# A change to a kernel

A Trainium2 kernel in raw Bass. Each change is traced through the code before it is run; then its result is given, and at the end why.

## The inputs

From the reference program:

~~~python
D_MODEL = 1024
BATCH = 1
SEQ = 512
DEPTH = 2
DEC_BATCH = 8
DEC_SEQ = 4
PAST_LEN = 4096
PAGE_SIZE = 128
HEAD_SIZE = 64
N_HEADS = D_MODEL // HEAD_SIZE
D_RWKV = N_HEADS * HEAD_SIZE
D_CONV = D_MODEL // 2
CONV_WIDTH = 31
LORA_DECAY = 64
LORA_ICLR = 64
LORA_GATE = 128
D_FF = 2816
SHIFT_W = 3 * D_RWKV + LORA_DECAY + LORA_ICLR + LORA_GATE
IN_W = SHIFT_W + 2 * D_CONV + 2 * D_MODEL
NORM_EPS = 1e-6
GN_EPS = 64e-5
LN_EPS = 1e-5
kernel_name = "rwkv7_conformer_conv_gated_hybrid_step"
_drawn_inputs = setup_inputs
def setup_inputs(seed: int = 0) -> dict:
    key = jax.random.key(seed)
    ks = iter(jax.random.split(key, 40))
    nrm = lambda shape, s: jax.random.normal(next(ks), shape, jnp.float32) * s
    gain = lambda shape: 1.0 + nrm(shape, 0.02)
    L, D, F, DA, DC = DEPTH, D_MODEL, D_FF, D_RWKV, D_CONV
    w0_base = jnp.linspace(-6.0, -1.0, DA, dtype=jnp.float32)
    return {
        'x_prompt': nrm((BATCH, SEQ, D), 1.0),
        'x_sample': nrm((DEC_BATCH, DEC_SEQ, D), 1.0),
        'state_wkv': nrm((L, DEC_BATCH, N_HEADS, HEAD_SIZE, HEAD_SIZE), 0.3),
        'state_shift': nrm((L, DEC_BATCH, D), 1.0),
        'state_conv': nrm((L, DEC_BATCH, CONV_WIDTH - 1, DC), 0.5),
        'ffn1_norm': gain((L, D)),
        'ffn1_w_gate': nrm((L, D, F), D ** -0.5),
        'ffn1_w_up': nrm((L, D, F), D ** -0.5),
        'ffn1_w_down': nrm((L, F, D), F ** -0.5),
        'mix_norm': gain((L, D)),
        'w_in': nrm((L, D, IN_W), D ** -0.5),
        'mu': jax.random.uniform(next(ks), (L, SHIFT_W), jnp.float32),
        'w0': w0_base[None, :] + nrm((L, DA), 0.1),
        'w_decay_up': nrm((L, LORA_DECAY, DA), 0.5 * LORA_DECAY ** -0.5),
        'a0': nrm((L, DA), 0.1),
        'w_iclr_up': nrm((L, LORA_ICLR, DA), 0.5 * LORA_ICLR ** -0.5),
        'w_gate_up': nrm((L, LORA_GATE, DA), LORA_GATE ** -0.5),
        'k_k': 0.85 + nrm((L, DA), 0.02),
        'k_a': gain((L, DA)),
        'r_k': nrm((L, N_HEADS, HEAD_SIZE), 0.1),
        'ln_x_g': gain((L, DA)),
        'ln_x_b': nrm((L, DA), 0.02),
        'conv_w': nrm((L, CONV_WIDTH, DC), CONV_WIDTH ** -0.5),
        'conv_b': nrm((L, DC), 0.02),
        'conv_ln_g': gain((L, DC)),
        'conv_ln_b': nrm((L, DC), 0.02),
        'w_conv_out': nrm((L, DC, D), DC ** -0.5),
        'w_out': nrm((L, D, D), D ** -0.5),
        'ffn2_norm': gain((L, D)),
        'ffn2_w_gate': nrm((L, D, F), D ** -0.5),
        'ffn2_w_up': nrm((L, D, F), D ** -0.5),
        'ffn2_w_down': nrm((L, F, D), F ** -0.5),
        'final_norm': gain((D,)),
    }
def setup_inputs(seed=0):
    import zlib
    import numpy as np
    out = dict(_drawn_inputs(seed))
    spreads = {}
    factors = {'ffn1_norm': 3.51,
     'ln_x_g': 30.956,
     'ln_x_b': 29.409,
     'conv_b': 3.168,
     'conv_ln_g': 20.618,
     'conv_ln_b': 20.585,
     'ffn2_norm': 5.147,
     'final_norm': 7.484,
     'r_k': 2.758}
    for name, (base, spread) in spreads.items():
        noise = np.random.default_rng([zlib.crc32(name.encode()), seed]).standard_normal(out[name].shape)
        drawn = base * np.exp(spread * noise) if base else spread * noise
        out[name] = __import__('jax').numpy.asarray(drawn.astype(out[name].dtype))
    for name, factor in factors.items():
        out[name] = (out[name] * factor).astype(out[name].dtype)
    return out
~~~

## The kernel

This version passes the check below. Parts that the changes do not touch are left out, as marked.

~~~python
from contextlib import ExitStack
import numpy as np
import concourse.bass as bass
# ... lines 4 to 9 stand in the diff
D = 1024
KT = D // 128
TP = 512
NB, NT = 8, 4
TS = NB * NT
T = TP + TS
TH = T + NB
N = 64
NH = D // N
DFF = 2816
FT = DFF // 128
DC = 512
CT = DC // 128
CW = 31
HIST = CW - 1
C = 64
NC = TP // C
PAIRS = NH // 2
LEVELS = 6
# ... lines 29 to 39 left out
Q_FFN1 = 0
Q_LORA = Q_FFN1 + FT
Q_CONV = Q_LORA + 1
Q_PAIR = Q_CONV + CT
Q_LATE = Q_PAIR + 2 * PAIRS
Q_OUT = Q_LATE + KT
Q_FFN2 = Q_OUT + KT // 2
Q_ALL = Q_FFN2 + FT
# ... lines 48 to 51 left out
class Steps:
    def __init__(self, sem, units, names, credit=2):
        self.sem, self.units, self.names, self.credit = sem, units, list(names), credit
    def after(self, l, unit, name):
        n = len(self.names)
        return (l * self.units + unit + self.credit) * n + self.names.index(name) + 1
def build(nc, xt, par, fnorm, shf, cs, s_in, wr, wpa, wpb, wl, wd, consts,
          y_out, wkvp_out, shift_out, convp_out, wkvs_out, convs_out):
    ctx = ExitStack()
    with ctx:
        def sb(name, shape):
            return ctx.enter_context(nc.sbuf_tensor(name, shape, F32))
        def sem(name):
            return ctx.enter_context(nc.semaphore(name))
# ... lines 66 to 73 stand in the diff
        shf_sb = sb("shf_sb", [128, L, KT, NB])
# ... lines 75 to 80 stand in the diff
        mask8 = K[:, K_MASK:K_MASK + 128]
        lev = K[:, K_LEV:K_LEV + LEVELS * C].rearrange("p (l t) -> p l t", l=LEVELS)
        i64 = K[:, K_I64:K_I64 + C]
        scan_keep = K[:, K_SCAN:K_SCAN + TP]
        eps_norm, eps_gn, eps_ln = (K[:, K_EPS + i:K_EPS + i + 1] for i in range(3))
        def P(name, i=0):
            return par_sb[:, bass.ds(COL[name] + i, 1)]
        class Take:
            def __init__(self, start):
                self.at = start
            def __call__(self, *dims):
                n = int(np.prod(dims))
                v = arena[:, self.at:self.at + n]
                self.at += n
                assert self.at <= 36896, self.at
                if len(dims) == 1:
                    return v
                names = "abcd"[:len(dims)]
# ... lines 99 to 107 stand in the diff
        UP = take(CT, HIST + TP)
        US = take(CT, NB, HIST + NT)
        DW = take(CT, T)
        SQT = take(PAIRS, 6, TS)
        SX = take(PAIRS, 3, TS)
        shared = take.at
        Y3 = take(3, TH + 1)
        D3 = take(3, T)
        LW, A, CC, PP, KQ, KK, KP, T1 = (take(T) for _ in range(8))
        GT, GA, GG, BON = take(T), take(T), take(T), take(T)
        PEND = take(NC)
        BK, BKH, ZV, AR, BKT, W = (take(NC, 128) for _ in range(6))
        GM = take(2, NC, 128)
        ML = [take(2, NC, C) for _ in range(2)]
        U, XI, AS = (take(2, NC // 2, C) for _ in range(3))
# ... lines 123 to 125 left out
        take = Take(shared)
        SS, M1, M2 = take(N, N), take(N, N), take(N, N)
        QA, QB = take(D), take(D)
        QT = take(6, NT, N)
        SA, SY, YT = take(N), take(NT, N), take(D)
        YF, YD, YR = take(PAIRS, TS), take(PAIRS, TS), take(PAIRS, TS)
        GB, OB = [take(T) for _ in range(2)], [take(T) for _ in range(2)]
        LQ = [D3[:, 0], D3[:, 1], KK, KP]
        CG = [KK, KP]
        def slots(x):
            return x.rearrange("p (e q) (s t) -> p e (q s) t", q=2, s=2)
        def tokens(x):
            return x[:, 0:TP].rearrange("p (e q t) -> p e q t", q=2, t=C)
        def bank2(s, n):
            return PS[:, 2 * s:2 * s + 2, 0:n]
        def two(a):
            return a.rearrange("p (a b) -> p a b", a=2)
        const_load, par_load, x_load = sem("const_load"), sem("par_load"), sem("x_load")
        ring_load = [sem(f"ring_load{i}") for i in range(2)]
        d_load = [sem(f"d_load{i}") for i in range(2)]
        mix_load, s_load = sem("mix_load"), sem("s_load")
        out_done, conv_out_done = sem("out_done"), sem("conv_out_done")
        q_put, q_got, y_put, y_got, s_out = (sem(n) for n in ("q_put", "q_got", "y_put", "y_got", "s_out"))
        gemm = Steps(sem("gemm_done"), 2 * Q_ALL, ["tile"], 4)
        xdone = Steps(sem("x_updated"), 3, [f"m{m}" for m in range(KT)], 1)
        norm_a = Steps(sem("norm_act"), 3, [f"sq{k}" for k in range(KT)] + ["rt"])
# ... lines 152 to 157 stand in the diff
        lora_a = Steps(sem("lora_act"), 1, ["y0", "y1", "tanh", "xa", "sg"])
        lora_g = Steps(sem("lora_pool"), 1, [f"d{i}{j}" for i in range(2) for j in range(3)])
        lora_v = Steps(sem("lora_dve"), 1, ["x0", "x1"])
        glu_a = Steps(sem("glu_act"), CT, ["sig"])
        glu_v = Steps(sem("glu_dve"), CT, ["u0", "u1", "us"])
        tap_v = Steps(sem("conv_tap"), CW, [f"{s}{c}" for c in range(CT) for s in "ps"])
        cln_p = Steps(sem("conv_ln_pe"), 1, ["mean", "var"])
        cln_a = Steps(sem("conv_ln_act"), 1, [f"sq{c}" for c in range(CT)] + ["rt"] + [f"out{c}" for c in range(CT)])
        cln_v = Steps(sem("conv_ln_dve"), 1, [f"dc{c}" for c in range(CT)] + ["ri"] + [f"n{c}" for c in range(CT)])
        fp = Steps(sem("front_pe"), PAIRS, ["kk", "dec", "gate", "icl", "g0", "tb", "g1", "tz", "bon"])
        fa = Steps(sem("front_act"), PAIRS, ["y0", "sqk", "rtk", "y1", "lw", "y2", "gt", "a", "p", "ip",
                                             "pw", "zv", "ga", "tb", "tz"])
        fg = Steps(sem("front_pool"), PAIRS, [f"d{i}{j}" for i in range(3) for j in range(3)]
                   + ["s_kk", "s_r", "s_v", "s_kp", "s_b", "s_gt", "s_ga"])
        fv = Steps(sem("front_dve"), PAIRS, ["x0", "inv0", "inv", "kk", "x1", "c", "x2", "t1", "kp", "b",
                                             "bk_b", "bk_k", "pend", "ar_a", "ar_0", "ar_r", "hat", "rk",
                                             "g0", "g1", "bon", "gg"])
        bon_g = Steps(sem("bonus_pool"), PAIRS, ["s"])
        hp = Steps(sem("head_norm_pe"), PAIRS, ["mean", "var"])
        ha = Steps(sem("head_norm_act"), PAIRS, ["sq", "rt"])
        hv = Steps(sem("head_norm_dve"), PAIRS, ["dc", "ri", "gn", "gnb", "ob", "z"])
        bp = Steps(sem("back_pe"), PAIRS, ["x0"] + [f"{s}{i}" for i in range(1, LEVELS) for s in "azt"][:-1]
                   + [f"{s}_{c}" for c in range(NC) for s in ("x", "sa", "s", "y")])
        bg = Steps(sem("back_pool"), PAIRS, [f"ml{i}" for i in range(1, LEVELS)])
        bv = Steps(sem("back_dve"), PAIRS,
                   ["m0l", "m0", "u0"] + [f"{s}{i}" for i in range(1, LEVELS) for s in "ux"][:-1]
                   + [f"{s}_{c}" for c in range(NC) for s in ("sa", "sl", "sh")])
        ba = Steps(sem("back_act"), PAIRS, ["x0"] + [f"a{i}" for i in range(1, LEVELS)]
                   + [f"{s}_{c}" for c in range(NC) for s in ("xs", "y")])
        late_a = Steps(sem("late_act"), KT, ["gb"])
        late_v = Steps(sem("late_dve"), KT, ["ob", "zp", "zs"])
        zero_g = Steps(sem("zeros_pool"), 1, ["y", "up", "zv", "s0"])
        sp_p = Steps(sem("sample_pe"), 1, ["tq0", "tq1", "ty", "mean", "var"])
        sp_a = Steps(sem("sample_act"), 1, ["qa", "qb", "yf", "sq", "rt"])
        SCAN = ["m", "sa", "u", "o", "v", "y", "r"]
        sp_v = Steps(sem("sample_dve"), NT, SCAN)
        sp_g = Steps(sem("sample_pool"), NT, ["sw", "vk"])
# ... lines 195 to 203 stand in the diff
            for s in ALL_STEPS[which]:
                eng.sem_inc(s.sem, len(s.names) * s.credit)
        def alone(eng):
            eng.sem_inc(waits_met, 1)
        def tile_after(l, q, half):
# ... lines 209 to 215 stand in the diff
            sp.dma_start(K[:, :], consts).then_inc(const_load, 16)
            sp.dma_start(X[:, :, :], xt).then_inc(x_load, 16)
            sp.dma_start(fn_sb[:, :], fnorm).then_inc(const_load, 16)
# ... lines 219 to 230 stand in the diff
                    for b in range(2):
# ... lines 232 to 244 stand in the diff
                ffn_loads(l, 0, Q_FFN1, 0)
                load_ring(l, Q_LORA, 0, wr_at(l, Q_LORA))
                sp.wait_ge(xdone.sem, xdone.after(l, 0, f"m{KT - 1}"))
                sp.dma_start(US.rearrange("p a b c -> p (a b c)"),
                             cs[bass.ds(l, 1)].rearrange("a p n -> p (a n)")).then_inc(mix_load, 16)
                with sp.Fori(0, CT // 2) as j:
                    for b in range(2):
                        load_ring(l, Q_CONV + b, j, wr_at(l, Q_CONV + b + 2 * j))
                sp.wait_ge(zero_g.sem, zero_g.after(l, 0, "zv"))
                sp.wait_ge(glu_v.sem, glu_v.after(l, CT - 1, "us"))
# ... lines 255 to 269 left out
                for i in range(6):
                    if i == 4:
                        sp.wait_ge(sp_a.sem, sp_a.after(l, 0, "qb"))
                    rows = QA[TS * i:TS * i + TS] if i < 4 else QB[TS * (i - 4):TS * (i - 4) + TS]
# ... lines 274 to 303 left out
        def _(pool):
# ... lines 305 to 357 left out
            def scan_step(l, t):
                pool.wait_ge(sp_v.sem, sp_v.after(l, t, "m"))
                pool.tensor_tensor(SS, SS, QT[:, 0, bass.ds(t, 1), :].broadcast_to([128, N, N]), ALU.mult
                                   ).then_inc(sp_g.sem, 1)
                pool.wait_ge(sp_v.sem, sp_v.after(l, t - 1, "v"))
# ... lines 363 to 369 stand in the diff
                pool.memset(UP[:, :, 0:HIST], 0.0).then_inc(zero_g.sem, 1)
                pool.memset(slots(ZV)[:, :, 0:4:3, :], 0.0).then_inc(zero_g.sem, 1)
                pool.memset(S0, 0.0).then_inc(zero_g.sem, 1)
                for i in range(2):
                    pool.wait_ge(lora_a.sem, lora_a.after(l, 0, f"y{i}"))
                    pool.wait_ge(zero_g.sem, zero_g.after(l, 0, "y"))
                    diff(l, lora_g, 0, i, Y3[:, i, :], D3[:, i, :])
                first_pair(l)
                with pool.Fori(0, PAIRS - 1) as p:
                    step_of_pairs(l, p)
                last_pair(l)
                pool.wait_ge(q_got, l * NB * 16 + NB * 16)
# ... lines 382 to 387 stand in the diff
            def tile(out, w, rhs, n, kt=KT):
                for half in range(2):
                    for k in range(kt):
                        last = pe.matmul(out[:, half, :], w[:, k, :], rhs[:, k, half * n:half * n + n],
                                         start=(k == 0), stop=(k == kt - 1))
                return last
            def norm(l, i):
                pe.wait_ge(xdone.sem, xdone.after(l, i - 1, "m4"))
                for k in range(KT):
                    pe.wait_ge(norm_a.sem, norm_a.after(l, i, f"sq{k}"))
                    for half in range(2):
# ... lines 399 to 421 stand in the diff
                pe.wait_ge(ring_load[Q_LORA % 2], ring_value(l, Q_LORA))
                for i in range(2):
                    tile(bank2(i, TH // 2), ring[Q_LORA % 2][:, i], H, TH // 2).then_inc(gemm.sem, 1)
            def conv_in(l):
                alone(pe)
                with pe.Fori(0, CT // 2) as j:
                    for b in range(2):
                        q = Q_CONV + b
                        pe.wait_ge(ring_load[q % 2], ring_value(l, q, j))
                        if b == 0:
                            pe.wait_ge(lora_a.sem, lora_a.after(l, 0, "y1"))
                        pe.wait_ge(glu_v.sem, glu_v.after(l, 2 * j + b - 2, "us"))
                        tile(bank2(2 * b, T // 2), ring[q % 2][:, 0], H, T // 2).then_inc(gemm.sem, 1)
                        pe.wait_ge(glu_a.sem, glu_a.after(l, 2 * j + b - 2, "sig"))
                        tile(bank2(2 * b + 1, T // 2), ring[q % 2][:, 1], H, T // 2).then_inc(gemm.sem, 1)
            def over_channels(l, steps, name, slot, x):
                for c in range(CT):
                    pe.wait_ge(steps.sem, steps.after(l, *name(c)))
                    for half in range(2):
                        last = pe.matmul(bank2(slot, T // 2)[:, half, :], ones, x(c)[:, half * T // 2:half * T // 2 + T // 2],
                                         start=(c == 0), stop=(c == CT - 1), skip_group_check=True)
                last.then_inc(cln_p.sem, 1)
            def conv_mean(l):
                over_channels(l, tap_v, lambda c: (CW - 1, f"s{c}"), 0, lambda c: DW[:, c, :])
            def conv_var(l):
                over_channels(l, cln_a, lambda c: (0, f"sq{c}"), 1, lambda c: LQ[c])
            def wide(out, w, rhs):
                for half in range(2):
                    last = pe.matmul(out[:, half, :], w, rhs[:, half * T // 2:half * T // 2 + T // 2],
                                     start=True, stop=True)
                return last
            F0, F1 = (bank2(i, TH // 2) for i in range(2))
            G0, G1 = (bank2(i, T // 2) for i in range(2))
            def part(l, p, i, k0, k1):
                q = Q_PAIR + i // 2
                out, n = ((F0, TH // 2), (F1, TH // 2), (F0, TH // 2), (G0, T // 2))[i]
                if k0 == 0:
                    if i % 2 == 0:
                        pe.wait_ge(ring_load[q % 2], ring_value(l, q, p))
                    if i == 0:
                        pe.wait_ge(fv.sem, fv.after(l, p - 1, "g1"))
                    elif i == 1:
                        pe.wait_ge(fa.sem, fa.after(l, p - 1, "tb"))
                        pe.wait_ge(ha.sem, ha.after(l, p - 2, "rt"))
                    elif i == 2:
                        pe.wait_ge(fa.sem, fa.after(l, p, "rtk"))
                    else:
                        pe.wait_ge(fa.sem, fa.after(l, p, "a"))
                for k in range(k0, k1):
                    for half in range(2):
                        last = pe.matmul(out[:, half, :], ring[q % 2][:, i % 2, k, :], H[:, k, half * n:half * n + n],
                                         start=(k == 0), stop=(k == KT - 1), skip_group_check=True)
                if k1 == KT:
                    last.then_inc(gemm.sem, 1)
            def low_rank(l, p, name):
                q = (Q_PAIR + 1) % 2
                if name == "dec":
                    pe.wait_ge(ring_load[q], ring_value(l, Q_PAIR + 1, p))
                    pe.wait_ge(fa.sem, fa.after(l, p, "y1"))
                    wide(G1, ring_mem[q][0:64, 2 * D:2 * D + 128], xwa[0:64]).then_inc(fp.sem, 1)
                elif name == "gate":
                    pe.wait_ge(fa.sem, fa.after(l, p, "lw"))
                    wide(G1, ring_mem[q][:, 2 * D + 128:2 * D + 256], sg).then_inc(fp.sem, 1)
                else:
                    pe.wait_ge(fa.sem, fa.after(l, p, "y2"))
                    wide(G0, ring_mem[q][64:128, 2 * D:2 * D + 128], xwa[64:128]).then_inc(fp.sem, 1)
            def key_norm(l, p):
                pe.wait_ge(fv.sem, fv.after(l, p - 1, "bon"))
                pe.wait_ge(fa.sem, fa.after(l, p, "sqk"))
# ... lines 491 to 494 left out
            def gram(l, p, h):
                base = 6 - 6 * h
                for c in range(NC):
                    r = slice(64 * h, 64 * h + 64)
                    last = pe.matmul(PS[:, base + c // 4, (c % 4) * 128:(c % 4) * 128 + 128], BK[r, c, :], AR[r, c, :],
                                     start=True, stop=True)
                last.then_inc(fp.sem, 1)
            def token_major(base, x):
                for c in range(NC):
                    last = pe.transpose(PS[:, base + c // 4, (c % 4) * 128:(c % 4) * 128 + 128], x[:, c, :], ident)
# ... lines 505 to 531 left out
            def blocks(bank, w, x):
                for h in range(2):
                    for e in range(NC // 2):
                        for q in range(2):
                            r = slice(64 * q, 64 * q + 64)
                            at = (h * (NC // 2) + e) * C
                            last = pe.matmul(PS[r, bank, at:at + C], w[r, h, e if w.shape[2] < NC else 2 * e + q, :],
# ... lines 539 to 561 left out
            def chunk(l, p, c, fill):
# ... lines 563 to 589 left out
                for h in range(2):
                    last = pe.matmul(PS[64 * h:64 * h + 64, 7, 0:C], W[:, c, h * N:h * N + N], GM[:, h, c, C:2 * C],
# ... lines 592 to 594 left out
            def step_of_pairs(l, p, first=False):
                n = p + 1
                def rows(i):
# ... lines 598 to 603 left out
                def fill_level(i, s):
# ... lines 605 to 607 left out
                    if i < 4:
                        at = 3 * i - 1
# ... lines 610 to 624 left out
                def fill_chunk(c, s):
                    at = 3 * c + s
# ... lines 627 to 661 left out
            def late(l):
# ... lines 663 to 665 left out
                for g, rows in ((0, 128), (1, 64)):
                    if g == 1:
                        pe.wait_ge(ha.sem, ha.after(l, PAIRS - 1, "rt"))
                        alone(pe)
                    for p in range(PAIRS):
                        last = pe.transpose(PS[0:rows, 2 * g + p // 4, (p % 4) * 128:(p % 4) * 128 + 128],
                                            SQT[:, p, 4 * g:4 * g + rows // TS, :].rearrange("p a t -> p (a t)"), ident)
                    last.then_inc(sp_p.sem, 1)
                pe.wait_ge(cln_a.sem, cln_a.after(l, 0, f"out{CT - 1}"))
                pe.wait_ge(sp_a.sem, sp_a.after(l, 0, "qb"))
                pe.wait_ge(hv.sem, hv.after(l, PAIRS - 1, "z"))
                alone(pe)
                with pe.Fori(0, KT // 2) as j:
                    for b in range(2):
                        q = Q_LATE + b
                        pe.wait_ge(ring_load[q % 2], ring_value(l, q, j))
                        pe.wait_ge(late_a.sem, late_a.after(l, 2 * j + b - 2, "gb"))
                        tile(bank2(2 * b, T // 2), ring[q % 2][:, 0], H, T // 2).then_inc(gemm.sem, 1)
                        pe.wait_ge(late_v.sem, late_v.after(l, 2 * j + b - 2, "ob"))
                        tile(bank2(2 * b + 1, T // 2), ring[q % 2][:, 1], DW, T // 2, CT).then_inc(gemm.sem, 1)
                pe.wait_ge(y_got, l * NB * 16 + NB * 16)
                pe.wait_ge(late_a.sem, late_a.after(l, KT - 1, "gb"))
                pe.wait_ge(late_v.sem, late_v.after(l, KT - 1, "ob"))
                alone(pe)
                for p in range(PAIRS):
                    last = pe.transpose(PS[:, 0, p * TS:(p + 1) * TS], YT[0:TS, p * 128:(p + 1) * 128], ident[0:TS, 0:TS])
                last.then_inc(sp_p.sem, 1)
                pe.wait_ge(sp_a.sem, sp_a.after(l, 0, "yf"))
                pe.matmul(PS[:, 2, 0:PAIRS * TS], blk, YF.rearrange("p a t -> p (a t)"), start=True, stop=True
                          ).then_inc(sp_p.sem, 1)
                pe.wait_ge(sp_a.sem, sp_a.after(l, 0, "sq"))
                pe.matmul(PS[:, 4, 0:PAIRS * TS], blk, YR.rearrange("p a t -> p (a t)"), start=True, stop=True
                          ).then_inc(sp_p.sem, 1)
            def mix_out(l):
                pe.wait_ge(spo_v.sem, spo_v.after(l, 0, "z"))
                alone(pe)
                with pe.Fori(0, KT // 4) as j:
                    for b in range(4):
                        q = Q_OUT + b // 2
                        pe.wait_ge(ring_load[q % 2], ring_value(l, q, j))
                        pe.wait_ge(xdone.sem, xdone.after(l, 1, "m0") + 4 * j + b - 4)
                        tile(bank2(b, T // 2), ring[q % 2][:, b % 2], Z, T // 2).then_inc(gemm.sem, 1)
            pe.wait_ge(const_load, 48)
            with pe.Fori(0, L) as l:
                norm(l, 0)
                ffn(l, 0, Q_FFN1)
                norm(l, 1)
                lora(l)
                conv_in(l)
                pe.wait_ge(lora_a.sem, lora_a.after(l, 0, "sg"))
                pe.wait_ge(glu_v.sem, glu_v.after(l, CT - 1, "us"))
# ... lines 717 to 726 left out
                ffn(l, 1, Q_FFN2)
            norm(L, 0)
        @block.scalar
        def _(act):
            grant(act, "act")
            def norm(l, i):
# ... lines 733 to 748 stand in the diff
                    act.activation(two(Y3[:, i, 1:1 + TH]), bank2(i, TH // 2), ACT.Copy).then_inc(lora_a.sem, 1)
                act.wait_ge(lora_v.sem, lora_v.after(l, 0, "x0"))
                act.activation(xwa[0:64], D3[0:64, 0, :], ACT.Tanh).then_inc(lora_a.sem, 1)
                act.activation(xwa[64:128], D3[64:128, 0, :], ACT.Copy).then_inc(lora_a.sem, 1)
                act.wait_ge(lora_v.sem, lora_v.after(l, 0, "x1"))
                act.activation(sg, D3[:, 1, :], ACT.Sigmoid).then_inc(lora_a.sem, 1)
            def glu(l):
                alone(act)
                with act.Fori(0, CT // 2) as j:
                    for b in range(2):
                        act.wait_ge(gemm.sem, tile_after(l, Q_CONV + b + 2 * j, 1))
# ... lines 760 to 791 left out
                act.wait_ge(fp.sem, fp.after(l, p, "gate"))
# ... lines 793 to 921 left out
            with act.Fori(0, L) as l:
# ... lines 923 to 929 left out
                alone(act)
                with act.Fori(1, PAIRS - 1) as p:
                    step_of_pairs(l, p)
                last_pair(l)
                late(l)
                norm(l, 2)
                ffn(l, 1, Q_FFN2)
            norm(L, 0)
# ... lines 938 to 970 stand in the diff
                    stt(D3[:, i, :], D3[:, i, :], P("mu", 24 + i), Y3[:, i, 1:1 + T], ALU.mult, ALU.add
                        ).then_inc(lora_v.sem, 1)
            def glu(l):
                dve.wait_ge(zero_g.sem, zero_g.after(l, 0, "up"))
                dve.wait_ge(mix_load, l * 16 + 16)
                alone(dve)
                h = T // 2
                with dve.Fori(0, CT // 2) as j:
# ... lines 979 to 1082 left out
                    dve.wait_ge(bv.sem, bv.after(l, p, "m0"))
# ... lines 1084 to 1315 left out
    wr, wpa, wpb, wl, wd = [], [], [], [], []
# ... lines 1317 to 1366 left out
~~~

## The check

Each version is built for the chip and then run in the instruction-level simulator with its race detector on. The run must end, and the outputs must be finite and agree with the reference within bounds. A version can fail by a data race, a semaphore race, a deadlock, NaN or inf, wrong values, a read of memory that it has not written, or a refusal by the build. The simulator fills memory that was never written with NaN and refuses most reads of bytes that still belong to an earlier tile.

## Change 1, to the kernel above

~~~diff
--- before.py
+++ after.py
@@ -4,6 +4,7 @@
 import concourse.mybir as mybir
 from concourse.alu_op_type import AluOpType as ALU
 F32 = mybir.dt.float32
+F32R = mybir.dt.float32r
 ACT = mybir.ActivationFunctionType
 AX = mybir.AxisListType
 L = 2
@@ -66,8 +67,15 @@
         scr_q = nc.dram_tensor("scr_q", [6 * TS, D], F32).ap()
         scr_y = nc.dram_tensor("scr_y", [NB * NH, NT * N], F32).ap()
         X = sb("X", [128, KT, T])
+        def shared_names(*tensors):
+            with ExitStack() as names:
+                return [names.enter_context(nc.sbuf_tensor(n, s, *(dt or (F32R,)))) for n, s, *dt in tensors]
+        H_hi, = shared_names(("H_hi", [128, KT, TH]))
         H = sb("H", [128, KT, TH])
-        ring_mem = [sb(f"ring{i}", [128, 2 * D + 256]) for i in range(2)]
+        ring_mem, W_lo = [], []
+        for i in range(2):
+            W_lo += shared_names((f"W_lo{i}", [128, 2, KT, 128]))
+            ring_mem.append(sb(f"ring{i}", [128, 2 * D + 256]))
         ring = [r[:, 0:2 * D].rearrange("p (a k m) -> p a k m", a=2, k=KT) for r in ring_mem]
         par_sb = sb("par_sb", [128, NPAR])
         fn_sb = sb("fn_sb", [128, KT])
@@ -75,6 +83,14 @@
         sho = sb("sho", [128, L, KT, 1 + NB])
         K = sb("K", [128, K_ALL])
         NR = sb("NR", [128, T])
+        mid_hi, mid_lo, H_lo, W_hi0, W_hi1 = shared_names(
+            ("mid_hi", [128, FT, T]), ("mid_lo", [128, FT, T]), ("H_lo", [128, KT, T]),
+            ("W_hi0", [128, 2, KT, 128]), ("W_hi1", [128, 2, KT, 128]))
+        W_hi = [W_hi0, W_hi1]
+        (_, D_lo1, D_hi0, D_hi1, gated, D_lo0) = shared_names(
+            ("mids", [128, 2 * FT * T]), ("D_lo1", [128, FT, 128]), ("D_hi0", [128, FT, 128]),
+            ("D_hi1", [128, FT, 128]), ("gated", [128, 2, T], F32), ("D_lo0", [128, FT, 128]))
+        D_hi, D_lo = [D_hi0, D_hi1], [D_lo0, D_lo1]
         arena = sb("arena", [128, 36896])
         PS = ctx.enter_context(nc.psum_tensor("PS", [128, 8, 512], F32))
         ident, ones, blk = (K[:, a:a + 128] for a in (K_ID, K_ONE, K_BLK))
@@ -99,9 +115,13 @@
                 return v.rearrange(f"p ({' '.join(names)}) -> p {' '.join(names)}",
                                    **{k: d for k, d in zip(names, dims)})
         take = Take(0)
-        mid = take(FT, T)
-        dring = [take(FT, 128) for _ in range(2)]
-        gsil = [take(T) for _ in range(2)]
+        take(2 * FT * T)
+        H_raw = Take(take.at)(KT, T)
+        d1 = take(FT, 128)
+        take(2 * FT * 128)
+        take(2 * T)
+        gsil = [gated[:, i, :] for i in range(2)]
+        dring = [take(FT, 128), d1]
         take = Take(0)
         Z = take(KT, T)
         xwa, sg = take(T), take(T)
@@ -152,6 +172,15 @@
         norm_p = Steps(sem("norm_pe"), 3, ["ss"])
         norm_v = Steps(sem("norm_dve"), 3, ["ri"] + [f"h{k}" for k in range(KT)])
         prev_v = Steps(sem("shift_dve"), 1, ["prev", "out0", "out1"])
+        hhi_a = Steps(sem("h_hi_act"), 2, [f"k{k}" for k in range(KT)])
+        hlo_g = Steps(sem("h_lo_pool"), 2, [f"k{k}" for k in range(3)])
+        hlo_v = Steps(sem("h_lo_dve"), 2, [f"k{k}" for k in range(3, KT)])
+        whi_a = Steps(sem("w_hi_act"), 2 * FT, ["gate", "up"])
+        wlo_v = Steps(sem("w_lo_dve"), 2 * FT, ["gate", "up"])
+        mhi_a = Steps(sem("mid_hi_act"), 2 * FT, ["hi"])
+        mlo_v = Steps(sem("mid_lo_dve"), 2 * FT, ["lo"])
+        dhi_a = Steps(sem("d_hi_act"), 2 * KT, ["p0", "p1"])
+        dlo_v = Steps(sem("d_lo_dve"), 2 * KT, ["p0", "p1"])
         silu_a = Steps(sem("ffn_silu"), 2 * FT, ["silu"])
         mul_v = Steps(sem("ffn_mul"), 2 * FT, ["mul"])
         down_p = Steps(sem("down_pe"), 2 * KT, ["down"])
@@ -195,9 +224,9 @@
         spo_v = Steps(sem("sample_out"), 1, ["dc", "ri", "gn", "g", "b", "ob", "og", "oa", "z"])
         ALL_STEPS = {
             "pe": [gemm, norm_p, down_p, cln_p, fp, bp, hp, sp_p],
-            "act": [norm_a, silu_a, lora_a, glu_a, cln_a, fa, ba, ha, late_a, sp_a],
-            "dve": [xdone, norm_v, prev_v, mul_v, lora_v, glu_v, tap_v, cln_v, fv, bv, hv, late_v, sp_v, spo_v],
-            "pool": [lora_g, fg, bg, bon_g, sp_g, zero_g],
+            "act": [norm_a, hhi_a, whi_a, mhi_a, dhi_a, silu_a, lora_a, glu_a, cln_a, fa, ba, ha, late_a, sp_a],
+            "dve": [xdone, norm_v, hlo_v, wlo_v, mlo_v, dlo_v, prev_v, mul_v, lora_v, glu_v, tap_v, cln_v, fv, bv, hv, late_v, sp_v, spo_v],
+            "pool": [hlo_g, lora_g, fg, bg, bon_g, sp_g, zero_g],
         }
         waits_met = sem("waits_met")
         def grant(eng, which):
@@ -209,7 +238,8 @@
             return gemm.after(l, 2 * q + half, "tile")
         RING_N = [(Q_ALL - i + 1) // 2 for i in range(2)]
         def ring_value(l, q0, j=0):
-            return (l * RING_N[q0 % 2] + q0 // 2 + j + 1) * 16
+            return (l * RING_N[q0 % 2] + q0 // 2 + j + 1) * 32
+        HALF = FT // 2
         block = ctx.enter_context(nc.Block())
         @block.sync
         def _(sp):
@@ -219,12 +249,18 @@
             sp.dma_start(shf_sb[:, :, :, :], shf).then_inc(const_load, 16)
             def load_ring(l, q0, j, src):
                 q = q0 + 2 * j
-                sp.wait_ge(gemm.sem, tile_after(l, q - 2, 1))
-                sp.dma_start(ring_mem[q0 % 2][:, 0:src.shape[-1]], src).then_inc(ring_load[q0 % 2], 16)
+                n = src.shape[-1]
+                for half, cols in enumerate((slice(0, D), slice(D, n))):
+                    sp.wait_ge(gemm.sem, tile_after(l, q - 2, half))
+                    sp.dma_start(ring_mem[q0 % 2][:, cols], src[:, cols]).then_inc(ring_load[q0 % 2], 16)
             def row(w, i):
                 return w[bass.ds(i, 1)].rearrange("a p n -> p (a n)")
             def wr_at(l, i):
                 return row(wr, l * WR_ALL + i)
+            def load_down(l, f, b, j):
+                sp.dma_start(dring[b].rearrange("p k m -> p (k m)"),
+                             wd[bass.ds(l * 2 * KT + f * KT + 2 * j + b, 1)].rearrange("a p n -> p (a n)")
+                             ).then_inc(d_load[b], 16)
             def ffn_loads(l, f, q0, i0):
                 alone(sp)
                 with sp.Fori(0, FT // 2) as j:
@@ -232,13 +268,17 @@
                         load_ring(l, q0 + b, j, wr_at(l, i0 + b + 2 * j))
                 if f == 1:
                     sp.wait_ge(xdone.sem, xdone.after(l, 1, f"m{KT - 1}"))
+                for b in range(2):
+                    if b == 0:
+                        sp.wait_ge(down_p.sem, down_p.after(l, f * KT - 2, "down"))
+                    else:
+                        sp.wait_ge(gemm.sem, tile_after(l, q0 + FT - 1, 1))
+                    load_down(l, f, b, 0)
                 alone(sp)
-                with sp.Fori(0, KT // 2) as j:
+                with sp.Fori(1, KT // 2) as j:
                     for b in range(2):
                         sp.wait_ge(down_p.sem, down_p.after(l, f * KT + 2 * j + b - 2, "down"))
-                        sp.dma_start(dring[b].rearrange("p k m -> p (k m)"),
-                                     wd[bass.ds(l * 2 * KT + f * KT + 2 * j + b, 1)].rearrange("a p n -> p (a n)")
-                                     ).then_inc(d_load[b], 16)
+                        load_down(l, f, b, j)
             with sp.Fori(0, L) as l:
                 sp.wait_ge(xdone.sem, xdone.after(l, -1, f"m{KT - 1}"))
                 sp.dma_start(par_sb[:, :], par[bass.ds(l, 1)].rearrange("a p n -> p (a n)")).then_inc(par_load, 16)
@@ -363,7 +403,12 @@
                 pool.tensor_tensor(M2, QT[:, 2, bass.ds(t, 1), :].rearrange("p a n -> p n a").broadcast_to([128, N, N]),
                                    QT[:, 1, bass.ds(t, 1), :].broadcast_to([128, N, N]), ALU.mult
                                    ).then_inc(sp_g.sem, 1)
+            def ffn_rows(l, f):
+                for k in range(3):
+                    pool.wait_ge(hhi_a.sem, hhi_a.after(l, f, f"k{k}"))
+                    pool.tensor_tensor(H_lo[:, k, :], H_raw[:, k, :], H_hi[:, k, 0:T], ALU.subtract).then_inc(hlo_g.sem, 1)
             with pool.Fori(0, L) as l:
+                ffn_rows(l, 0)
                 pool.wait_ge(xdone.sem, xdone.after(l, 0, f"m{KT - 1}"))
                 alone(pool)
                 pool.memset(Y3[:, :, 0:1], 0.0).then_inc(zero_g.sem, 1)
@@ -382,6 +427,7 @@
                 alone(pool)
                 with pool.Fori(0, NT) as t:
                     scan_step(l, t)
+                ffn_rows(l, 1)
         @block.tensor
         def _(pe):
             grant(pe, "pe")
@@ -399,23 +445,49 @@
                         last = pe.matmul(bank2(0, T // 2)[:, half, :], ones, H[:, k, half * T // 2:half * T // 2 + T // 2],
                                          start=(k == 0), stop=(k == KT - 1), skip_group_check=True)
                 last.then_inc(norm_p.sem, 1)
+            def split_tile(out, w_hi, w_lo, x_hi, x_lo, ks, kt):
+                n = T // 2
+                for k in ks:
+                    for half in range(2):
+                        cols = slice(half * n, half * n + n)
+                        pe.matmul(out[:, half, :], w_hi[:, k, :], x_hi[:, k, cols],
+                                  start=(k == 0), stop=False, skip_group_check=True)
+                    for half in range(2):
+                        cols = slice(half * n, half * n + n)
+                        pe.matmul(out[:, half, :], w_hi[:, k, :], x_lo[:, k, cols],
+                                  start=False, stop=False, skip_group_check=True)
+                    for half in range(2):
+                        cols = slice(half * n, half * n + n)
+                        last = pe.matmul(out[:, half, :], w_lo[:, k, :], x_hi[:, k, cols],
+                                         start=False, stop=(k == kt - 1), skip_group_check=True)
+                return last
             def ffn(l, f, q0):
-                pe.wait_ge(norm_v.sem, norm_v.after(l, 2 * f, f"h{KT - 1}"))
+                pe.wait_ge(hlo_g.sem, hlo_g.after(l, f, "k2"))
+                pe.wait_ge(hlo_v.sem, hlo_v.after(l, f, f"k{KT - 1}"))
                 alone(pe)
                 with pe.Fori(0, FT // 2) as j:
                     for b in range(2):
-                        pe.wait_ge(ring_load[(q0 + b) % 2], ring_value(l, q0 + b, j))
-                        pe.wait_ge(silu_a.sem, silu_a.after(l, f * FT + 2 * j + b - 2, "silu"))
-                        tile(bank2(2 * b, T // 2), ring[(q0 + b) % 2][:, 0], H, T // 2).then_inc(gemm.sem, 1)
-                        pe.wait_ge(mul_v.sem, mul_v.after(l, f * FT + 2 * j + b - 2, "mul"))
-                        tile(bank2(2 * b + 1, T // 2), ring[(q0 + b) % 2][:, 1], H, T // 2).then_inc(gemm.sem, 1)
-                pe.wait_ge(mul_v.sem, mul_v.after(l, f * FT + FT - 1, "mul"))
+                        t = f * FT + 2 * j + b
+                        s = (q0 + b) % 2
+                        pe.wait_ge(wlo_v.sem, wlo_v.after(l, t, "gate"))
+                        pe.wait_ge(silu_a.sem, silu_a.after(l, t - 2, "silu"))
+                        split_tile(bank2(2 * b, T // 2), W_hi[s][:, 0], W_lo[s][:, 0], H_hi, H_lo, range(KT), KT
+                                   ).then_inc(gemm.sem, 1)
+                        pe.wait_ge(wlo_v.sem, wlo_v.after(l, t, "up"))
+                        pe.wait_ge(mul_v.sem, mul_v.after(l, t - 2, "mul"))
+                        split_tile(bank2(2 * b + 1, T // 2), W_hi[s][:, 1], W_lo[s][:, 1], H_hi, H_lo, range(KT), KT
+                                   ).then_inc(gemm.sem, 1)
+                pe.wait_ge(mlo_v.sem, mlo_v.after(l, f * FT + FT - 1, "lo"))
                 alone(pe)
                 with pe.Fori(0, KT // 4) as j:
                     for b in range(4):
-                        pe.wait_ge(d_load[b % 2], ((l * 2 + f) * (KT // 2) + 2 * j + b // 2 + 1) * 16)
-                        pe.wait_ge(xdone.sem, xdone.after(l, 2 * f, "m0") + 4 * j + b - 4)
-                        tile(bank2(b, T // 2), dring[b % 2], mid, T // 2, FT).then_inc(down_p.sem, 1)
+                        m = 4 * j + b
+                        pe.wait_ge(xdone.sem, xdone.after(l, 2 * f, "m0") + m - 4)
+                        for h in range(2):
+                            pe.wait_ge(dlo_v.sem, dlo_v.after(l, f * KT + m, f"p{h}"))
+                            last = split_tile(bank2(b, T // 2), D_hi[b % 2], D_lo[b % 2], mid_hi, mid_lo,
+                                              range(h * HALF, h * HALF + HALF), FT)
+                        last.then_inc(down_p.sem, 1)
             def lora(l):
                 pe.wait_ge(norm_v.sem, norm_v.after(l, 1, f"h{KT - 1}"))
                 pe.wait_ge(prev_v.sem, prev_v.after(l, 0, "prev"))
@@ -733,16 +805,53 @@
                 for k in range(KT):
                     act.wait_ge(xdone.sem, xdone.after(l, i - 1, f"m{k}"))
                     act.activation(H[:, k, 0:T], X[:, k, :], ACT.Square).then_inc(norm_a.sem, 1)
+                if i % 2 == 0 and l is not L:
+                    split_weights(l, i // 2, (Q_FFN1, Q_FFN2)[i // 2], 0, 0, 0)
                 act.wait_ge(norm_p.sem, norm_p.after(l, i, "ss"))
                 act.activation(two(NR[:, :]), bank2(0, T // 2), ACT.Sqrt, scale=1.0 / D, bias=eps_norm
                                ).then_inc(norm_a.sem, 1)
+            def split_weights(l, f, q0, j, b, u):
+                s = (q0 + b) % 2
+                act.wait_ge(ring_load[s], ring_value(l, q0 + b, j) - 16 * (1 - u))
+                act.activation(W_hi[s][:, u], ring[s][:, u], ACT.Copy).then_inc(whi_a.sem, 1)
+            def split_down(l, f, b, j, q0):
+                act.wait_ge(d_load[b], ((l * 2 + f) * (KT // 2) + j + 1) * 16)
+                for h in range(2):
+                    ks = slice(h * HALF, h * HALF + HALF)
+                    act.activation(D_hi[b][:, ks], dring[b][:, ks], ACT.Copy).then_inc(dhi_a.sem, 1)
             def ffn(l, f, q0):
+                split_weights(l, f, q0, 0, 0, 1)
+                for k in range(KT):
+                    act.wait_ge(norm_v.sem, norm_v.after(l, 2 * f, f"h{k}"))
+                    act.activation(H_hi[:, k, 0:T], H_raw[:, k, :], ACT.Copy).then_inc(hhi_a.sem, 1)
+                def silu(t, b):
+                    act.wait_ge(gemm.sem, tile_after(l, q0 + t, 0))
+                    act.wait_ge(mlo_v.sem, mlo_v.after(l, f * FT + t - 2, "lo"))
+                    act.activation(two(gsil[b]), bank2(2 * b, T // 2), ACT.Silu).then_inc(silu_a.sem, 1)
+                def mid_high(t, b):
+                    act.wait_ge(mul_v.sem, mul_v.after(l, f * FT + t, "mul"))
+                    act.activation(mid_hi[:, bass.ds(t, 1), :].rearrange("p a t -> p (a t)"), gsil[b], ACT.Copy
+                                   ).then_inc(mhi_a.sem, 1)
                 alone(act)
-                with act.Fori(0, FT // 2) as j:
+                with act.Fori(0, FT // 2 - 1) as j:
                     for b in range(2):
-                        act.wait_ge(gemm.sem, tile_after(l, q0 + b + 2 * j, 0))
-                        act.wait_ge(mul_v.sem, mul_v.after(l, f * FT + 2 * j + b - 2, "mul"))
-                        act.activation(two(gsil[b]), bank2(2 * b, T // 2), ACT.Silu).then_inc(silu_a.sem, 1)
+                        silu(2 * j + b, b)
+                        for u in range(2):
+                            split_weights(l, f, q0, j + b, 1 - b, u)
+                        mid_high(2 * j + b, b)
+                silu(FT - 2, 0)
+                for u in range(2):
+                    split_weights(l, f, q0, FT // 2 - 1, 1, u)
+                mid_high(FT - 2, 0)
+                silu(FT - 1, 1)
+                act.wait_ge(gemm.sem, tile_after(l, q0 + FT - 1, 1))
+                split_down(l, f, 0, 0, q0)
+                mid_high(FT - 1, 1)
+                alone(act)
+                with act.Fori(0, KT // 2 - 1) as j:
+                    split_down(l, f, 1, j, q0)
+                    split_down(l, f, 0, j + 1, q0)
+                split_down(l, f, 1, KT // 2 - 1, q0)
             def lora(l):
                 for i in range(2):
                     act.wait_ge(gemm.sem, tile_after(l, Q_LORA, i))
@@ -938,33 +1047,65 @@
         @block.vector
         def _(dve):
             grant(dve, "dve")
-            mid2 = mid.rearrange("p t (a b) -> p (t a) b", a=2)
             X2 = X[:, :, :].rearrange("p t (a b) -> p (t a) b", a=2)
             def tt(out, a, b, op):
                 return dve.tensor_tensor(out, a, b, op)
             def stt(out, a, s, b, op0, op1):
                 return dve.scalar_tensor_tensor(out, a, s, b, op0, op1)
             def norm(l, i, gain):
+                if i % 2 == 0 and l is not L:
+                    split_weights(l, i // 2, (Q_FFN1, Q_FFN2)[i // 2], 0, 0, 0)
+                rows = H_raw if i % 2 == 0 and l is not L else H
                 dve.wait_ge(norm_a.sem, norm_a.after(l, i, "rt"))
                 dve.reciprocal(NR[:, :], NR[:, :]).then_inc(norm_v.sem, 1)
                 dve.wait_ge(norm_v.sem, norm_v.after(l, i, "ri"))
                 for k in range(KT):
-                    stt(H[:, k, 0:T], X[:, k, :], gain(k), NR[:, :], ALU.mult, ALU.mult).then_inc(norm_v.sem, 1)
+                    stt(rows[:, k, 0:T], X[:, k, :], gain(k), NR[:, :], ALU.mult, ALU.mult).then_inc(norm_v.sem, 1)
+            def split_weights(l, f, q0, j, b, u):
+                s = (q0 + b) % 2
+                dve.wait_ge(whi_a.sem, whi_a.after(l, f * FT + 2 * j + b, ("gate", "up")[u]))
+                tt(W_lo[s][:, u], ring[s][:, u], W_hi[s][:, u], ALU.subtract).then_inc(wlo_v.sem, 1)
+            def split_down(l, f, b, j):
+                for h in range(2):
+                    ks = slice(h * HALF, h * HALF + HALF)
+                    dve.wait_ge(dhi_a.sem, dhi_a.after(l, f * KT + 2 * j + b, f"p{h}"))
+                    tt(D_lo[b][:, ks], dring[b][:, ks], D_hi[b][:, ks], ALU.subtract).then_inc(dlo_v.sem, 1)
             def ffn(l, f, q0):
+                for k in range(3, KT):
+                    dve.wait_ge(hhi_a.sem, hhi_a.after(l, f, f"k{k}"))
+                    tt(H_lo[:, k, :], H_raw[:, k, :], H_hi[:, k, 0:T], ALU.subtract).then_inc(hlo_v.sem, 1)
+                split_weights(l, f, q0, 0, 0, 1)
+                def product(t, b):
+                    dve.wait_ge(silu_a.sem, silu_a.after(l, f * FT + t, "silu"))
+                    dve.wait_ge(gemm.sem, tile_after(l, q0 + t, 1))
+                    tt(two(gsil[b]), two(gsil[b]), bank2(2 * b + 1, T // 2), ALU.mult).then_inc(mul_v.sem, 1)
+                def mid_low(t, b):
+                    dve.wait_ge(mhi_a.sem, mhi_a.after(l, f * FT + t, "hi"))
+                    at = bass.ds(t, 1)
+                    tt(mid_lo[:, at, :].rearrange("p a t -> p (a t)"), gsil[b],
+                       mid_hi[:, at, :].rearrange("p a t -> p (a t)"), ALU.subtract).then_inc(mlo_v.sem, 1)
+                def update(m, b):
+                    dve.wait_ge(down_p.sem, down_p.after(l, f * KT + m, "down"))
+                    x = X2[:, bass.ds(2 * m, 2), :]
+                    stt(x, bank2(b, T // 2), 0.5, x, ALU.mult, ALU.add).then_inc(xdone.sem, 1)
                 alone(dve)
-                with dve.Fori(0, FT // 2) as j:
+                with dve.Fori(0, FT // 2 - 1) as j:
                     for b in range(2):
-                        t = 2 * j + b
-                        dve.wait_ge(silu_a.sem, silu_a.after(l, f * FT + t, "silu"))
-                        dve.wait_ge(gemm.sem, tile_after(l, q0 + t, 1))
-                        tt(mid2[:, bass.ds(2 * t, 2), :], two(gsil[b]), bank2(2 * b + 1, T // 2), ALU.mult
-                           ).then_inc(mul_v.sem, 1)
-                with dve.Fori(0, KT // 4) as j:
-                    for b in range(4):
-                        m = 4 * j + b
-                        dve.wait_ge(down_p.sem, down_p.after(l, f * KT + m, "down"))
-                        x = X2[:, bass.ds(2 * m, 2), :]
-                        stt(x, bank2(b, T // 2), 0.5, x, ALU.mult, ALU.add).then_inc(xdone.sem, 1)
+                        for u in range(2):
+                            split_weights(l, f, q0, j + b, 1 - b, u)
+                        product(2 * j + b, b)
+                        mid_low(2 * j + b, b)
+                for u in range(2):
+                    split_weights(l, f, q0, FT // 2 - 1, 1, u)
+                product(FT - 2, 0)
+                mid_low(FT - 2, 0)
+                product(FT - 1, 1)
+                split_down(l, f, 0, 0)
+                mid_low(FT - 1, 1)
+                for m in range(KT):
+                    if m < KT - 1:
+                        split_down(l, f, (m + 1) % 2, (m + 1) // 2)
+                    update(m, m % 4)
             def lora(l):
                 for i in range(2):
                     dve.wait_ge(lora_g.sem, lora_g.after(l, 0, f"d{i}2"))
~~~

### Trace

1. The hunks, in order.
   - `F32R` is added.
   - `shared_names` opens tensors and closes them at return. `H_hi` precedes `H`, and `W_lo{i}` precedes `ring{i}`.
   - Two groups of names precede `arena`: `mid_hi`, `mid_lo`, `H_lo`, `W_hi0/1`, then `mids`, `D_lo1`, `D_hi0/1`, `gated`, `D_lo0`.
   - Of the FFN views, `dring` moves within `arena`, `H_raw` is added there, and `gsil` becomes a view of `gated`.
   - Nine new `Steps` are added and granted.
   - `ring_value` goes from 16 to 32 per tile. `load_ring` issues two DMAs on one semaphore, and the first down loads are peeled.
   - Pool gains `ffn_rows`.
   - PE gains `split_tile` with float32r operands.
   - ACT writes the high parts, and DVE the low parts except the rows of `H_lo` that Pool's `ffn_rows` writes. The DVE down loop is unrolled.

2. Do the aliases land where intended? In fp32 words per partition, the first group is:
   - `mid_hi` 0..11968, `mid_lo` ..23936, `H_lo` ..28288, `W_hi0` ..30336, `W_hi1` ..32384.

   The second group is:
   - `D_lo1` 23936..26752, `D_hi0` ..29568, `D_hi1` ..32384, `gated` ..33472, `D_lo0` ..36288.

   The views give `H_raw` 23936..28288, `dring[1]` 23936..26752 and `dring[0]` 33472..36288. So `H_lo`, `D_lo0` and `D_lo1` are computed in place, and all lie below 36896. `H_hi` has the 8*552 words of `H`. `W_lo` takes 2048 of the 2304 words of a ring. Nothing grows.

3. Is every new name written before it is read? PE reads `H_hi[:, k, cols]` up to 544, and ACT writes `0:T`. `W_hi` and `W_lo` are written for both `u`. `D_hi` and `D_lo` are written in halves 0..10 and 11..21, and `mid_hi` and `mid_lo` at each `t` of 0..21. All are written under the same F32R name by ACT, DVE or Pool, all in SBUF, which those engines may access. The product is hi*hi + hi*lo + lo*hi, so only lo*lo is dropped. The values should stay close.

4. Do increments follow tile order? ACT produces tile 0 gate in `norm` and up in `ffn`. Then j=0 gives (0,1) = tile 1 and (1,0) = tile 2; j=5 gives tiles 11 and 12; j=9 gives 19 and 20; the tail gives 21. DVE matches. Down: m=0 is peeled, the loop gives 1,2 .. 5,6, and the tail gives 7. DVE issues the split for m+1 before `update(m)`, giving 0..7. The counts agree.

5. Is old arena data still in use when the new FFN names are written? At `norm(l, 0)` ACT has waited for every `m{k}` of the previous FFN, so the down matmuls reading `D_hi` are complete before `W_hi0` is written. `H_raw` is written after `rt`, which follows `ss` and the same waits. At f=1 the writes follow `xdone` of the mix. `dring[1]` is loaded after `tile_after(l, q0 + FT - 1, 1)`, and ACT waits for that tile before `D_hi0` covers `H_lo` and `W_hi0`. `dring[0]` lies above `gated`, so loading it early touches no current FFN operand. The output DMAs of the mixing state are in left-out lines, so their waits stay undecided.

6. Could the PE tiles overrun their PSUM readers? Gate tile t waits for silu t-2, and up tile t for mul t-2. Each half of `bank2` is its own bank, with one `start=True` per half. The first down tile waits for the last `lo`, and m waits for `xdone` m-4. These orders close PSUM.

7. Does the loop deadlock? ACT runs silu t, splits t+1, then mid_high t. The load of t+1 needs only gemm t-1. DVE splits t+1, then forms product t. PE needs silu t-2 and mul t-2. The last silu precedes `split_down(l, f, 0, 0, q0)`, and SP can issue that load after its ring loads. No cycle appears.

8. The ring load comes next. For each tile: `sp.wait_ge(gemm.sem, tile_after(l, q - 2, half))`, then `sp.dma_start(ring_mem[q0 % 2][:, cols], ...).then_inc(ring_load[q0 % 2], 16)`. For layer 0, q=0, `tile_after` gives (-4+0+4)+1 = 1 and (-4+1+4)+1 = 2, both met by the grant of 4. Both DMAs of ring 0 are therefore issued with no wait on any completion, and both add to `ring_load0`.

9. What does the reader wait for? `act.wait_ge(ring_load[s], ring_value(l, q0 + b, j) - 16 * (1 - u))`: for q=0, u=0 this is 32-16 = 16. Then it reads `ring[0][:, 0]`, the 1024 words of the first DMA. Can something other than the first DMA raise the count to 16? The second DMA adds 16 to the same semaphore, and nothing makes its increments follow the first's. The Trainium skill, on why a DMA increments its semaphore by 16, says that two in-flight DMAs sharing one semaphore can meet the intermediate wait before the earlier one has landed, and it asks for one semaphore per in-flight slot. Being on SP's one queue gives no completion order either.

10. Does a later trip close it? For q=10, half 0 waits for gate of q=8 and half 1 for up of q=8. Up of q=8 depends on `wlo_v` of q=8, not on the first DMA of q=10, so both may be in flight. ACT waits for 6*32-16 = 176, and either DMA's increments can supply the step from 160. For q=20 the target is 11*32-16 = 336, with the same two producers. The `u=1` wait takes the full 32 and is sound, as are the PE waits in `lora` and `conv_in`.

11. Was this present before? The old load had one DMA per tile, and the next into the slot was gated by matmuls that had consumed the first. `const_load` is waited for by PE only at its total of 48. The two `d_load` semaphores each have one DMA in flight, since each new load follows a down tile that used the old one. The partial wait on `ring_load` is new.

12. Does releasing the ring's first half early break other stages? `lora` reads `ring[..][:, i]` for tile i, `conv_in` 0 then 1, `part` `i % 2`, and `mix_out` `b % 2`. Low-rank columns start at 2D, in the second DMA. Half 0 is free when gemm half 0 is done.

13. Weighing: layout, tile order, PSUM and in-place low parts close on the printed waits. The wait for 16 on `ring_load0` does not: two unordered DMAs can meet it on the very first tile. A semaphore race report is the expected first failure. A detector that treats completions of one queue as ordered would leave the version passing, which the skill's account of the hardware does not support.

Verdict before the run: it fails with a semaphore race (chance of passing: 35 in 100).

### Result

The version failed with a semaphore race.

~~~text
SemaphoreRace: Activation (I-5759) waits for semaphore $103 ring_load0 >= 16, which can be met by SP (I-100) (incremented it to 16) and also by SP (I-112) (incremented it to 32): on hardware the wait may pass after either.
~~~

## Trying a fix

Step 9 found it: Activation I-5759 waits for 16 on ring_load0, while SP's I-100 and I-112 are the unordered half loads. Step 10's full wait is unsound too: the next tile's first half may supply a count. Each load must follow its slot's previous completion.

~~~diff
--- before.py
+++ after.py
@@ -253,4 +253,5 @@
                 for half, cols in enumerate((slice(0, D), slice(D, n))):
                     sp.wait_ge(gemm.sem, tile_after(l, q - 2, half))
+                    sp.wait_ge(ring_load[q0 % 2], ring_value(l, q0, j) - 32 + 16 * half)
                     sp.dma_start(ring_mem[q0 % 2][:, cols], src[:, cols]).then_inc(ring_load[q0 % 2], 16)
             def row(w, i):
~~~

Before each half load SP waits for everything issued earlier into that slot: 0 then 16 for the first tile, 32 then 48 for the next. Later increments are thus ordered after those a reader counts. The added wait depends only on loads already issued, so it should close no cycle. Totals and space stay unchanged. The remaining risk is a fault the early stop hid, likeliest at arena reuse against left-out output transfers. Chance of passing: 73 in 100.

The patched version passed the check.

The patched version passed, though it was not run on a chip. The patch cures the fault with more order than needed: it gives up the overlap of one slot's two halves, and SP holds later loads behind the wait. ACT still starts on the gate half alone. "Each load must follow" is too strong, since a semaphore for each half would also separate the counts. The pass bears out the forecast that no cycle closes.

## Why change 1 failed

The deciding rule: an increment that a wait did not count is safe when it is ordered after that wait, or after the increments counted. The Trainium skill's page on DMA gives the reason: a shared count does not tell whose bytes landed.

Before the change each tile had one DMA, and the next into that slot waited for matmuls that PE issued only after its wait for the whole tile.

A chip could be harmed too: ACT could read columns of the gate half that had not landed. That was not run.

The trace in hindsight. The forecast was right; steps 8 and 9 decided it. Step 10's targets of 176 and 336 recount correctly, but its claim that the `u=1` wait "is sound" is false. For tiles 1 to 19 of each FFN, the next load of half 0 into the slot waits only for the gate matmuls, which do not need half 1, so it could supply part of the 32. In tile 0 those matmuls follow ACT's full wait, and SP loads the slots of tiles 20 and 21 again only after it has issued the down loads. The PE waits that step 10 names do hold.

The run settles step 13's doubt about a detector that "treats completions of one queue as ordered" as far as this wait goes: this one does not order the increments of these two loads on one semaphore. Step 5 left the output DMAs of the mixing state undecided; the patched version's pass reported no fault there.

To carry over. When one load is split into two DMAs so that a consumer can start on the first part, check whether both add to one semaphore while in flight. If so, a wait for the first part is unsound, and even a wait for the full sum holds only where the next load's increments are ordered after that wait or after the increments it counts. Order the loads, or give each part its own semaphore.
